# A change to a kernel

A Trainium2 kernel in Tile. Each change is traced through the code before it is run; then its result is given, and at the end why.

## The inputs

From the reference program:

~~~python
D_MODEL = 1024
BATCH = 1
SEQ = 128
DEPTH = 2
DEC_BATCH = 1
DEC_SEQ = 1024
PAST_LEN = 128
GRID_W = 64
MLA_HEADS = 8
Q_LORA = 256
KV_LORA = 128
QK_NOPE = 64
QK_ROPE = 32
V_HEAD = 64
QK_HEAD = QK_NOPE + QK_ROPE
MLA_W = MLA_HEADS * V_HEAD
CONV_W = 256
CONV_GROUPS = 4
RET_HEADS = 4
RET_DK = 64
RET_DV = 64
RET_W = RET_HEADS * RET_DV
RET_CHUNK = 128
MIX_W = MLA_W + CONV_W + RET_W
IN_COLS = Q_LORA + KV_LORA + QK_ROPE + 3 * CONV_W + 2 * RET_HEADS * RET_DK + 2 * RET_W
FFN_HIDDEN = ((8 * D_MODEL // 3 + 255) // 256) * 256
Q_BLOCK = 128
ROPE_THETA = 10000.0
EPS = 1e-6
kernel_name = "hybrid_mla_conv_retention_dit_step"
_drawn_inputs = setup_inputs
def setup_inputs(seed: int = 0) -> dict:
    key = jax.random.key(seed)
    ks = jax.random.split(key, 25)
    f32 = jnp.float32
    def nrm(k, shape, scale=1.0):
        return jax.random.normal(k, shape, f32) * scale
    def gain(k, shape):
        return 1.0 + 0.05 * jax.random.normal(k, shape, f32)
    p = 1.0 - jnp.power(2.0, -5.0 - jnp.arange(RET_HEADS, dtype=f32))
    decay_logit = jnp.log(p) - jnp.log1p(-p)
    return {
        "x_prompt": nrm(ks[0], (BATCH, SEQ, D_MODEL)),
        "x_sample": nrm(ks[1], (DEC_BATCH, DEC_SEQ, D_MODEL)),
        "cache_ckv": nrm(ks[2], (DEC_BATCH, DEPTH, PAST_LEN, KV_LORA)),
        "cache_kpe": nrm(ks[3], (DEC_BATCH, DEPTH, PAST_LEN, QK_ROPE)),
        "state_ret": nrm(ks[4], (DEC_BATCH, DEPTH, 2, RET_HEADS, RET_DK, RET_DV), 0.1),
        "c": nrm(ks[5], (DEC_BATCH, D_MODEL)),
        "c_ctx": nrm(ks[6], (D_MODEL,)),
        "ada_w": nrm(ks[7], (DEPTH, D_MODEL, 6 * D_MODEL), 0.3 * D_MODEL ** -0.5),
        "ada_b": nrm(ks[8], (DEPTH, 6 * D_MODEL), 0.01),
        "norm1_g": gain(ks[9], (DEPTH, D_MODEL)),
        "norm2_g": gain(ks[10], (DEPTH, D_MODEL)),
        "w_in": nrm(ks[11], (DEPTH, D_MODEL, IN_COLS), D_MODEL ** -0.5),
        "q_norm_g": gain(ks[12], (DEPTH, Q_LORA)),
        "kv_norm_g": gain(ks[13], (DEPTH, KV_LORA)),
        "w_q_up": nrm(ks[14], (DEPTH, Q_LORA, MLA_HEADS * QK_HEAD), Q_LORA ** -0.5),
        "w_kv_up": nrm(ks[15], (DEPTH, KV_LORA, MLA_HEADS * (QK_NOPE + V_HEAD)), KV_LORA ** -0.5),
        "q_head_norm_g": gain(ks[16], (DEPTH, QK_HEAD)),
        "k_head_norm_g": gain(ks[17], (DEPTH, QK_HEAD)),
        "conv_w": nrm(ks[18], (DEPTH, 3, CONV_W), 3 ** -0.5),
        "ret_decay_fwd": decay_logit[None, :] + nrm(ks[19], (DEPTH, RET_HEADS), 0.1),
        "ret_decay_bwd": decay_logit[None, :] + nrm(ks[20], (DEPTH, RET_HEADS), 0.1),
        "w_o": nrm(ks[21], (DEPTH, MIX_W, D_MODEL), MIX_W ** -0.5),
        "w_ffn_gate": nrm(ks[22], (DEPTH, D_MODEL, FFN_HIDDEN), D_MODEL ** -0.5),
        "w_ffn_up": nrm(ks[23], (DEPTH, D_MODEL, FFN_HIDDEN), D_MODEL ** -0.5),
        "w_ffn_down": nrm(ks[24], (DEPTH, FFN_HIDDEN, D_MODEL), FFN_HIDDEN ** -0.5),
    }
def setup_inputs(seed=0):
    import zlib
    import numpy as np
    out = dict(_drawn_inputs(seed))
    spreads = {}
    factors = {'cache_ckv': 8.0,
     'cache_kpe': 8.0,
     'state_ret': 8.0,
     'norm2_g': 4.689,
     'q_norm_g': 8.0,
     'q_head_norm_g': 8.0,
     'k_head_norm_g': 8.0}
    for name, (base, spread) in spreads.items():
        noise = np.random.default_rng([zlib.crc32(name.encode()), seed]).standard_normal(out[name].shape)
        drawn = base * np.exp(spread * noise) if base else spread * noise
        out[name] = __import__('jax').numpy.asarray(drawn.astype(out[name].dtype))
    for name, factor in factors.items():
        out[name] = (out[name] * factor).astype(out[name].dtype)
    return out
~~~

## The kernel

This version passes the check below. Parts that the changes do not touch are left out, as marked.

~~~python
from contextlib import ExitStack
import concourse.bass as bass
import concourse.tile as tile
from concourse import mybir
from concourse._compat import with_exitstack
F32 = mybir.dt.float32
F32R = mybir.dt.float32r
AF = mybir.ActivationFunctionType
ALU = mybir.AluOpType
AX = mybir.AxisListType
P = 128
L = 2
KD = 8
T = 1152
CH = 384
ORDER = (1, 2, 0)
HW = 288
HORDER = (1, 0)
NTT = 9
# ... lines 20 to 25 stand in the diff
IN_FM = ["rk0", "rk1", "rq0", "rq1", "rg0", "rg1", "q0", "q1", "kv",
         "gc0", "xi0", "gb0", "gc1", "xi1", "gb1"]
MAGIC = 0x5F3759DF
CT, CM, CB, RX = 0.7, 1.4, 0.7, 0.5
RA, RB, LEAD, GAP = 1.3, 0.7, 14, 5
def segs(c):
    if c == 0:
        return [(0, 128, 0), (128, 384, 1)]
    return [(c * CH, (c + 1) * CH, 1)]
def span(c):
    return (c * CH, CH) if isinstance(c, int) else c
def subs(w):
    return [min(o, w - P) for o in range(0, w, P)]
COLS = [[[(0, 64, 0, 0), (128, 352, 64, 1)], [(64, 128, 0, 0), (352, 576, 64, 1)]],
        [[(576, 864, 0, 1)], [(864, 1152, 0, 1)]]]
NSP = [[(0, 352), (352, 224)], [(576, 288), (864, 288)]]
class Net:
    def __init__(self, ctx, tc, a, o):
        self.tc, self.nc, self.a, self.o = tc, tc.nc, a, o
        pool = lambda n, **k: ctx.enter_context(tc.tile_pool(name=n, **k))
# ... lines 46 to 52 stand in the diff
        self.n = 0
        self.after = None
        self.fin = None
        self.ready = []
    def _nm(self, s):
        self.n += 1
        return f"{s}_{self.n}"
    def S(self, name, shape=(P, T), dt=F32):
        return self.sp.tile(list(shape), dt, tag="S", name=self._nm(name))
    def Tt(self, name, shape=(P, CH), dt=F32):
        return self.tp.tile(list(shape), dt, tag="T", name=self._nm(name))
    def sm(self, name, shape, dt=F32, bufs=2):
        return self.mp.tile(list(shape), dt, tag=name, name=self._nm(name), bufs=bufs)
    def C(self, name, shape, dt=F32):
        return self.cp.tile(list(shape), dt, tag=name, name=self._nm(name))
    def mm(self, shape=(P, CH)):
        return self.pm.tile(list(shape), F32, tag="mm", name=self._nm("mm"))
    def ax(self, shape=(P, 512)):
        return self.px.tile(list(shape), F32, tag="ax", name=self._nm("ax"))
    def order(self):
        q = []
# ... lines 74 to 86 stand in the diff
        a = self.a
        k, l = key[0], key[1]
        if k == "in":
            return a["w_in_fm"][l, key[2]], 1024
        if k == "woa":
# ... lines 92 to 109 stand in the diff
        for i in shape[1:]:
            n *= i
        names = "abc"[:len(shape) - 1]
        t = self.W()[:, :n]
        return t.rearrange(f"p ({' '.join(names)}) -> p {' '.join(names)}", **dict(zip(names[1:], shape[2:])))
# ... lines 115 to 142 stand in the diff
        with self.tc.issue_after(self.after):
            return self.nc.sync.dma_start(out=dst, in_=src)
    def W(self, dt=F32):
        return self.wp.tile([P, 1024], dt, tag="W", name=self._nm("W"), bufs=NW)
    def hilo(self, raw, hi, lo):
        self.nc.scalar.copy(hi, raw)
        self.nc.gpsimd.tensor_tensor(lo, raw, hi.bitcast(F32), op=ALU.subtract)
        return hi, lo
    def get(self, key, ahead=1):
        while not self.ready or (len(self.ready) <= ahead and self.qpos < len(self.queue)):
            self.prep_next()
        k, got = self.ready.pop(0)
        assert k == key, (k, key)
        return got
    def mm3(self, ps, terms, first=True, last=True):
        n = len(terms)
        for i, (wh, wl, xh, xl) in enumerate(terms):
            self.nc.tensor.matmul(ps, wh, xh, start=first and i == 0, stop=False)
            self.nc.tensor.matmul(ps, wh, xl, start=False, stop=False)
            self.nc.tensor.matmul(ps, wl, xh, start=False, stop=last and i == n - 1)
    def rsq(self, ms, shape):
        V = self.nc.vector
        y, t = self.sm("rsy", shape), self.sm("rst", shape)
        yi = y.bitcast(mybir.dt.int32)
        V.tensor_scalar(yi, ms.bitcast(mybir.dt.int32), 1, None, ALU.logical_shift_right)
        V.tensor_scalar(yi, yi, -1, MAGIC, ALU.mult, ALU.add)
        for _ in range(3):
            V.tensor_tensor(t, y, y, op=ALU.mult)
            V.scalar_tensor_tensor(t, t, -0.5, ms, ALU.mult, ALU.mult)
            V.scalar_tensor_tensor(y, t, 1.5, y, ALU.add, ALU.mult)
        return y
    def rms_cols(self, sqs, inv, heads=1):
        pc = self.ax((P, 3, heads))
        if heads == 1:
            for i, sq in enumerate(sqs):
                self.rms_sum(pc, sq, i == 0, i == len(sqs) - 1)
        else:
            for j in range(3):
                for i, sq in enumerate(sqs):
                    self.nc.tensor.matmul(pc[:, j, :], sq[:, j * P:(j + 1) * P], self.bsel,
                                          start=(i == 0), stop=(i == len(sqs) - 1))
        return self.rms_bcast(pc, inv)
    def rms_sum(self, pc, sq, first, last, t0=0):
        pc = pc.rearrange("p a b -> p (a b)")
        ss = subs(sq.shape[1])
        for j, o in enumerate(ss):
            self.nc.tensor.matmul(pc, sq[:, o:o + P], self.unit[:, t0 + j, :pc.shape[1]],
                                  start=first and j == 0, stop=last and j == len(ss) - 1)
    def rms_bcast(self, pc, inv):
        return self.rms_rows(self.rms_rsq(pc, inv), pc.shape[2])
    def rms_rsq(self, pc, inv):
        n = pc.shape[1] * pc.shape[2]
        ms = self.sm("rsm", (P, n))
        self.nc.vector.tensor_scalar(ms, pc.rearrange("p a b -> p (a b)"), inv, EPS, ALU.mult, ALU.add)
        return self.rsq(ms, (P, n))
    def rms_rows(self, y, heads=1, width=CH):
        nc = self.nc
        R = self.ax()[:, :width]
        if heads == 1:
            for j, o in enumerate(subs(width)):
                nc.tensor.matmul(R[:, o:o + P], y[:, j:j + 1].to_broadcast([P, P]), self.ident,
                                 start=True, stop=True)
            return R
        w = P // heads
        for j in range(3):
            for e in range(heads):
                i = j * heads + e
                nc.tensor.matmul(R[e * w:(e + 1) * w, j * P:(j + 1) * P], y[:, i:i + 1].to_broadcast([P, w]),
                                 self.ident, start=True, stop=True)
        return R
# ... lines 213 to 218 left out
        self.unit = self.C("unit", (P, 9, 9))
# ... lines 220 to 240 left out
    def ada_work(self, l, gs, slots=False):
        nc = self.nc
        for g in gs:
            ps = self.ax()
            for k in range(KD):
                ws = []
# ... lines 247 to 268 left out
        o, _ = VEC["sel"]
# ... lines 270 to 282 left out
    def ada_half(self, e, ks):
        nc = self.nc
        ws = []
# ... lines 286 to 289 left out
        self.after = i.ins
        return ws
    def ada_half_mm(self, ps, ws, ks=range(KD)):
# ... lines 293 to 297 left out
    def ada_half_cols(self, e, ps):
# ... lines 299 to 301 left out
        o, _ = VEC["sel2"]
# ... lines 303 to 307 left out
        hs = slice(4 * e, 4 * e + 4)
# ... lines 309 to 313 left out
    def tick(self, n=1):
        for _ in range(n):
            next(self.side, None)
    def norm_alloc(self, n=KD):
        hi = [self.S("hh", dt=F32R) for _ in range(n)]
        lo = [self.S("hl", dt=F32R) for _ in range(n)]
# ... lines 320 to 322 left out
        for _ in self.norm_sq_steps(x, c, out, engs):
            pass
        return out[0]
    def norm_sq_steps(self, x, c, out, engs=None):
        nc = self.nc
        t0, w = span(c)
        s = slice(t0, t0 + w)
        sqs = []
        for k in range(KD):
            t = self.Tt("sq", (P, w))
            nc.scalar.activation(t, x[k][:, s], AF.Square)
            if k < 2:
                sqs.append(t)
            else:
                (engs or (nc.vector, nc.gpsimd))[k % 2].tensor_tensor(sqs[k % 2], sqs[k % 2], t, op=ALU.add)
            if k == KD - 1:
                nc.vector.tensor_tensor(sqs[0], sqs[0], sqs[1], op=ALU.add)
                out.append(sqs[0])
            yield
    def norm_sum(self, sq):
        pc = self.ax((P, len(subs(sq.shape[1])), 1))
        self.rms_sum(pc, sq, True, True)
        return pc
# ... lines 346 to 349 left out
    def norm_apply(self, *args):
        for _ in self.norm_apply_steps(*args):
            pass
    def norm_apply_steps(self, l, w, x, h, c, y, ks=range(KD)):
        nc = self.nc
        s = slice(c * CH, (c + 1) * CH)
        for k in ks:
            t = self.Tt("xn")
            lo = h[1][k]
            for t0, t1, i in segs(c):
                A, B = self.ab[l][:, w, k, i:i + 1], self.mod[l][:, 3 * w, k, i:i + 1]
                r = slice(t0 - c * CH, t1 - c * CH)
                d = slice(t0, t1)
                nc.vector.scalar_tensor_tensor(t[:, r], x[k][:, d], A, y[:, r], ALU.mult, ALU.mult)
                nc.scalar.activation(h[0][k][:, d], t[:, r], AF.Identity, bias=B)
                if k % 2:
                    nc.scalar.activation(t[:, r], t[:, r], AF.Identity, bias=B)
                else:
                    nc.vector.scalar_tensor_tensor(lo[:, d], t[:, r], B, h[0][k][:, d].bitcast(F32), ALU.add, ALU.subtract)
            if k % 2:
                nc.gpsimd.tensor_tensor(lo[:, s], t, h[0][k][:, s].bitcast(F32), op=ALU.subtract)
            yield
    def fm(self, w, x, nk, c, ps, k0=0, k1=None):
# ... lines 373 to 382 left out
        V = nc.vector
        V.tensor_scalar(A, x, -1.0, None, ALU.mult)
        V.tensor_tensor(A, A, x, op=ALU.max)
# ... lines 386 to 389 left out
        V.tensor_tensor(Cc, Cc, Dd, op=ALU.mult)
        for _ in range(3):
# ... lines 392 to 394 left out
        V.tensor_tensor(Cc, Cc, Dd, op=ALU.mult)
        V.tensor_tensor(Dd, Cc, Cc, op=ALU.mult)
# ... lines 397 to 400 left out
        V.tensor_tensor(E, E, Cc, op=ALU.mult)
# ... lines 402 to 423 left out
        o, _ = VEC["kidx"]
# ... lines 425 to 431 left out
    def retention(self, l, rq, rk, rv, rg, mix):
# ... lines 433 to 475 left out
        for c in range(3):
            n0 = max(3 * c, 1)
# ... lines 478 to 508 left out
            cs = slice(c * CH, (c + 1) * CH)
            for p in range(2):
                sq = self.Tt("rsq")
# ... lines 512 to 518 left out
    def in_start(self, l):
        nc, a = self.nc, self.a
        R = {}
        tw = R["tw"] = []
        for k0 in range(0, KD, 3):
            n = min(3, KD - k0)
            view = lambda t: t[:, :n * 288].rearrange("p (a b) -> p a b", a=n)
            raw, hi, lo = view(self.W()), view(self.W(F32R)), view(self.W(F32R))
            nc.sync.dma_start(out=raw, in_=a["w_in_tm"][l, :, k0:k0 + n, :])
            tw.append(self.hilo(raw, hi, lo))
        kpe = R["kpe"] = self.sm("kpe", (P, 10, 32), bufs=1)
        nc.sync.dma_start(out=kpe[:, 9, :], in_=a["kpe_ctx"][l])
        rvt = [self.S("rv", (P, 9, P)) for _ in range(2)]
        R["rvt"] = rvt
        R["rv"] = lambda n, h: rvt[h // 2][:, n, h % 2 * 64:h % 2 * 64 + 64]
        return R
# ... lines 535 to 561 left out
    def in_first(self, x, ya, R, load_x):
# ... lines 563 to 575 left out
        for n, ps in zip(tms, pt):
            self._tm(ps, h, sl(n), R["tw"], half[0])
        for _ in range(2):
            self.rk_tiles(0, R)
        pr = [self.ax()[:, :CH] for _ in range(2)]
        sb = self.norm_sq(x, b, [nc.vector] * 2)
        self.fm(R["wrk"][0], h, KD, a, pr[0], 0, 4)
        yb = self.rms_rsq(self.norm_sum(sb), 1.0 / 1024)
        self.fm(R["wrk"][1], h, KD, a, pr[1], 0, 4)
        yb = self.rms_rows(yb)
# ... lines 586 to 598 left out
        for n, ps in zip(tms, pt):
            self._tm(ps, h, sl(n), R["tw"], half[1])
            self.tm_out(R, n, ps)
        sc = self.norm_sq(x, c)
        head = lambda c, i: self.in_chunk(0, h, R, c, i)
# ... lines 604 to 612 left out
    def in_proj(self, l, h, R, ticks):
# ... lines 614 to 622 left out
        yc = {}
        for i in range(2, len(IN_FM)):
# ... lines 625 to 639 left out
            for c in range(3):
                cs = slice(c * CH, (c + 1) * CH)
# ... lines 642 to 696 left out
    def _tm(self, ps, h, s, tw, ks=range(KD)):
# ... lines 698 to 703 left out
    def conv_u(self, gc, u, ps, c):
        cs = slice(c * CH, (c + 1) * CH)
# ... lines 706 to 708 left out
        o, _ = VEC["conv"]
# ... lines 710 to 715 left out
        self.nc.scalar.activation(hi, ps, AF.Copy, scale=g)
        self.nc.vector.scalar_tensor_tensor(lo, ps, g, hi.bitcast(F32), ALU.mult, ALU.subtract)
    def lat_sum(self, ps, pc, first, last, t0, more=None):
        sq = self.Tt("lsq")
# ... lines 720 to 723 left out
    def kv_scale(self, l, R, pc):
# ... lines 725 to 731 left out
        y2 = R["kvs2"] = self.sm("kvs2", (P, 10), bufs=1)
        nc.vector.tensor_tensor(y2, ys, ys, op=ALU.mult)
# ... lines 734 to 738 left out
    def mla_tables(self, l, R):
        nc, a = self.nc, self.a
        raw = self.Tt("cctx", (P, P))
# ... lines 742 to 744 left out
        nc.vector.tensor_tensor(cl, raw, ch.bitcast(F32), op=ALU.subtract)
        R["cctx"] = (ch, cl)
        cs = self.Tt("cossin", (P, 2, 8, 16))
        nc.sync.dma_start(out=cs, in_=a["rope"])
        o, _ = VEC["grope"]
# ... lines 750 to 762 left out
        nc.vector.reduce_sum(sk, t, axis=AX.X)
# ... lines 764 to 784 left out
    def pair_weights(self, l, p, R):
        if ("w", p) not in R:
            raw = self.W()[:, :640]
# ... lines 788 to 791 left out
    def pair_prep(self, l, p, R):
# ... lines 793 to 803 left out
        ssq = self.sm("ssq", (P, 4, 10))
# ... lines 805 to 810 left out
        for t in range(10):
# ... lines 812 to 831 left out
            sq = self.Tt("sqj", (P, 2, 96))
# ... lines 833 to 838 left out
        V = nc.vector
# ... lines 840 to 846 left out
        for b in range(2):
            self.rope(q[b][:, :, :, 64:96], R["rtab"][:, :, 4 * b:4 * b + 4])
            t0, n = 1 + 4 * b, 4 + b
# ... lines 850 to 863 left out
        nc, V = self.nc, self.nc.vector
        pr, prv, r = R["pr", p]
        at = self.attn_tile(p, R)
# ... lines 867 to 879 left out
        ps = self.ax((P, 2, P))
# ... lines 881 to 883 left out
        V.reduce_max(m, ps, axis=AX.X)
# ... lines 885 to 905 left out
        o, _ = VEC["ghead"]
# ... lines 907 to 913 left out
        for src, hi, lo, g, nt in ((k, kh, kl, gk, 9), (q, qh, ql, gq, 8)):
# ... lines 915 to 935 left out
        nc.vector.reduce_max(mn, mx, axis=AX.X)
# ... lines 937 to 939 left out
        o, _ = VEC["eye8"]
# ... lines 941 to 992 left out
        at = self.attn_tile(h // 2, R)
        b = 64 * (h % 2)
        pd = self.ax()
        for qc in range(2):
# ... lines 997 to 1003 left out
        for qc in range(2):
# ... lines 1005 to 1009 left out
    def attention(self, l, R, x):
# ... lines 1011 to 1031 left out
        hs, ps = heads(), pairs()
# ... lines 1033 to 1056 left out
        for _ in ps:
            pass
    def mix_load(self, mix, js, A):
        for j in js:
            while mix[j] is None:
                yield
            raw = self.S("mr")
            self.nc.sync.dma_start(out=raw, in_=mix[j])
            hi, lo = self.S("mh", dt=F32R), self.S("ml", dt=F32R)
            for c in range(3):
                s = slice(c * CH, (c + 1) * CH)
                self.nc.scalar.copy(hi[:, s], raw[:, s])
                self.nc.vector.tensor_tensor(lo[:, s], raw[:, s], hi[:, s].bitcast(F32), op=ALU.subtract)
            A[0].append(hi)
            A[1].append(lo)
            yield
    def resid(self, x, m, ps, l, j, c):
        for t0, t1, i in segs(c):
            self.nc.vector.scalar_tensor_tensor(
                x[m][:, t0:t1], ps[:, t0 - c * CH:t1 - c * CH], self.mod[l][:, j, m, i:i + 1], x[m][:, t0:t1],
                ALU.mult, ALU.add)
    def w_o(self, l, R, x):
        A = R["A"]
        for m in range(KD):
            w = self.get(("woa", l, m))
            for c in range(3):
                ps = self.mm()
                self.fm(w, A, 6, c, ps)
                self.resid(x, m, ps, l, 2, c)
                self.finish()
        last = []
        for t in (R["attn", 2], R["attn", 3]):
            hi, lo = self.S("mh", dt=F32R), self.S("ml", dt=F32R)
            for c in range(3):
                s = slice(c * CH, (c + 1) * CH)
                self.nc.scalar.copy(hi[:, s], t[:, s])
                self.nc.vector.tensor_tensor(lo[:, s], t[:, s], hi[:, s].bitcast(F32), op=ALU.subtract)
            last.append((hi, lo))
        ws = [self.get(("wob", l, j), ahead=0) for j in range(2)]
        return lambda H: self.rows_tail(l, 2, x, H, [(ws, lambda jj, c, H: tuple(
            t[:, H * 2 * HW + c * HW:H * 2 * HW + (c + 1) * HW] for t in last[jj]))], False)
    def resid_half(self, x, m, ps, l, j, H, c, paired):
        if paired:
            cols = COLS[H][c]
        else:
            a = 2 * HW * H + HW * c
            cols = [(0, P, 0, 0), (P, HW, P, 1)] if a == 0 else [(a, a + HW, 0, 1)]
        for t0, t1, p0, i in cols:
            self.nc.vector.scalar_tensor_tensor(
                x[m][:, t0:t1], ps[:, p0:p0 + t1 - t0], self.mod[l][:, j, m, i:i + 1], x[m][:, t0:t1],
                ALU.mult, ALU.add)
    def rows_tail(self, l, j, x, H, groups, paired, out=None):
        for gi, (ws, act) in enumerate(groups):
            for m in range(KD):
                d = slice(m * P, (m + 1) * P)
                for c in range(2):
                    ps = self.mm((P, HW))
                    terms = []
                    for jj, w in enumerate(ws):
                        xh, xl = act(jj, c, H)
                        terms.append((w[0][:, d], w[1][:, d], xh, xl))
                    self.mm3(ps, terms)
                    self.resid_half(x, m, ps, l, j, H, c, paired)
                if out is not None and gi == len(groups) - 1:
                    s = slice(2 * HW * H, 2 * HW * (H + 1))
                    self.nc.sync.dma_start(out=out[:, m, s], in_=x[m][:, s])
# ... lines 1123 to 1156 stand in the diff
            yield
    def half_rsq(self, H, sqs):
        out = []
        for n, sq in enumerate(sqs):
            y = self.rms_rsq(self.norm_sum(sq), 1.0 / 1024)
            k = self.sm(f"yh{H}{n}", (P, 3), bufs=1)
            self.nc.vector.tensor_copy(k[:, :y.shape[1]], y)
            out.append(k)
        return out
    def half_apply(self, l, x, H, ys, h):
        nc = self.nc
        R = [self.rms_rows(y, 1, w) for y, (_, w) in zip(ys, NSP[H])]
        ab, mod = self.ab[l][:, 1], self.mod[l][:, 3]
        for kp in range(4):
            b = self.S("hb", (P, 4, HW))
            for e in range(2):
                k = kp + 4 * e
                for c in range(2):
                    for t0, t1, p0, i in COLS[H][c]:
                        n = 0 if t1 <= NSP[H][1][0] else 1
                        o = t0 - NSP[H][n][0]
                        nc.vector.scalar_tensor_tensor(b[:, (1 - c, 2 + c)[e], p0:p0 + t1 - t0], x[k][:, t0:t1],
                                                       ab[:, k, i:i + 1], R[n][:, o:o + t1 - t0], ALU.mult, ALU.mult)
                v = b[:, 2 * e:2 * e + 2]
                for lo, hi, i in ((0, 64, 0), (64, HW, 1)) if H == 0 else ((0, HW, 1),):
                    nc.scalar.activation(v[:, :, lo:hi], v[:, :, lo:hi], AF.Identity, bias=mod[:, k, i:i + 1])
            t = self.S("ht", (P, 4, HW))
            B12, B11, B21, B22 = (b[:, i] for i in range(4))
            V = nc.vector
            V.tensor_tensor(t[:, 0], B12, B11, op=ALU.subtract)
            V.tensor_tensor(t[:, 1], B22, t[:, 0], op=ALU.subtract)
            V.tensor_tensor(t[:, 2], B22, B12, op=ALU.subtract)
            V.tensor_tensor(t[:, 3], B21, t[:, 1], op=ALU.subtract)
            th, tl = self.hilo(t, self.S("hth", (P, 4, HW), F32R), self.S("htl", (P, 4, HW), F32R))
            if kp % 2 == 0:
                X, Y, Z = (self.S(n, (P, 4, HW), F32R) for n in ("hx", "hy", "hz"))
# ... lines 1193 to 1197 left out
            for i0, i1, hi, lo in cuts:
                nc.scalar.copy(hi, b[:, i0:i1])
                V.tensor_tensor(lo, b[:, i0:i1], hi.bitcast(F32), op=ALU.subtract)
            ops = {f"T{i + 1}": (th[:, i], tl[:, i]) for i in range(4)}
            for n, (xh, ih), (xl, il) in zip(("B11", "B21", "B22"), bh, bl):
                ops[n] = (xh[:, ih], xl[:, il])
            h.append(ops)
            yield
    def gate_up(self, W, h, first=False):
# ... lines 1207 to 1213 stand in the diff
        def p7(ps):
            add(t7, u2, ps)
            add(c22, t5, ps)
        todo = [("A11", "B11", p1), ("A12", "B21", lambda ps: add(c11, m1, ps)), ("S2", "T2", lambda ps: add(u2, m1, ps)),
                ("S1", "T1", lambda ps: add(t5, u2, ps)), ("S3", "T3", p7), ("S4", "B22", lambda ps: add(c12, t5, ps)),
                ("A22", "T4", lambda ps: add(c21, t7, ps))]
        n = 4 if first else 1
        for i0 in [0] + list(range(n, 7)):
            some = todo[i0:i0 + (n if i0 == 0 else 1)]
            ps = [(self.mm if (i0 + i) % 2 else self.ax)((P, HW)) for i in range(len(some))]
            for k in range(4):
                d = slice(k * P, (k + 1) * P)
                for p, (a, b, _) in zip(ps, some):
# ... lines 1227 to 1268 stand in the diff
        for _ in ga:
# ... lines 1270 to 1297 stand in the diff
        self.consts()
        self.ada_start()
        x = [self.S("x") for _ in range(KD)]
        def load_x(c):
            s = slice(c * CH, (c + 1) * CH)
            for k in range(KD):
                self.load(x[k][:, s], a["xT"][:, k, s])
        load_x(ORDER[0])
        self.side = iter(())
        y = self.norm_scale(self.norm_sq(x, ORDER[0]))
        ya = self.S("ya", (P, CH))
        nc.scalar.copy(ya, y)
        w0 = self.ada_half(0, range(4))
        self.R = self.in_start(0)
# ... lines 1312 to 1315 left out
        tail = None
        spill = a["xT"]
        for l in range(L):
            if l == 0:
                self.side = self.ada_work(0, (1, 2))
            else:
                for _ in self.side:
                    pass
            R = self.R
            R["rk"] = []
            if l == 0:
                h = self.in_first(x, ya, R, load_x)
            else:
                h = self.norm_alloc()
                self.boundary(tail, l, x, h, lambda c, i: self.in_chunk(l, h, R, c, i))
                spill = self.tc.dram_tile([P, KD, T], F32, name="xspill")
                for k in range(KD):
                    nc.sync.dma_start(out=spill[:, k, :], in_=x[k])
            self.after = None
            self.in_proj(l, h, R, 2 if l == 0 else 0)
            for _ in self.side:
                pass
            self.attention(l, R, x)
# ... lines 1339 to 1345 stand in the diff
      ("conv", 6, L), ("decay", 8, L), ("ada_b", 48, L), ("cond", 16, 1), ("sel", 8, 1), ("sel2", 4, 1), ("kidx", 2, 1), ("eye8", 8, 1)]
VEC, _o = {}, 0
for _n, _c, _k in _W:
    VEC[_n] = (_o, _c)
    _o += _c * _k
NVEC = _o
@with_exitstack
def trunk(ctx: ExitStack, tc: tile.TileContext, a, o):
    Net(ctx, tc, a, o).run()
def host_arrays(i):
    import numpy as np
    g = {k: np.asarray(v) for k, v in i.items()}
    out = {}
    def cont(x):
        return np.ascontiguousarray(x)
    def ktiles(w):
        return w.reshape(w.shape[0] // P, P, w.shape[1]).transpose(1, 0, 2)
    xs = np.concatenate([g["x_prompt"][0], g["x_sample"][0]], axis=0)
    out["xT"] = cont(xs.T.reshape(KD, P, T).transpose(1, 0, 2))
    perm = np.concatenate([np.arange(0, 8), np.arange(16, 24), np.arange(8, 16), np.arange(24, 32)])
# ... lines 1366 to 1368 left out
    out["w_in_fm"] = cont(np.stack([np.stack([ktiles(w[l][:, off[n]:off[n] + P]).reshape(P, KD * P) for n in IN_FM])
                                    for l in range(L)]))
    tmc = np.concatenate([384 + perm, np.arange(1696, 1952)])
    out["w_in_tm"] = cont(np.stack([ktiles(w[l][:, tmc]) for l in range(L)]))
    hperm = np.concatenate([np.arange(64), 64 + perm])
    qkv = []
    for l in range(L):
        row = []
        for p in range(4):
            cq = np.concatenate([(2 * p + j) * 96 + hperm for j in range(2)])
            ck = np.concatenate([(2 * p + j) * 128 + np.arange(64) for j in range(2)]
                                + [(2 * p + j) * 128 + 64 + np.arange(64) for j in range(2)])
            row.append(np.concatenate([ktiles(g["w_q_up"][l][:, cq]).reshape(P, 384), g["w_kv_up"][l][:, ck]], axis=1))
        qkv.append(np.stack(row))
    out["w_qkv"] = cont(np.stack(qkv))
    rows = np.concatenate([np.arange(512, 768), np.arange(768, 1024), np.arange(0, 256)])
    out["w_oa"] = cont(np.stack([np.stack([ktiles(g["w_o"][l][rows][:, m * P:(m + 1) * P]).reshape(P, 6 * P)
                                           for m in range(KD)]) for l in range(L)]))
    out["w_ob"] = cont(g["w_o"][:, 256:512, :].reshape(L, 2, P, 1024))
    for n in ("gate", "up"):
# ... lines 1389 to 1395 stand in the diff
    out["state_ret"] = cont(g["state_ret"][0].transpose(0, 1, 3, 2, 4))
    f32 = np.float32
    cols = []
    def cl(x, n):
        cols.append(x.reshape(L * n, P).T)
    cl(g["norm1_g"], 8)
    cl(g["norm2_g"], 8)
    cl(g["q_norm_g"], 2)
    cl(g["kv_norm_g"], 1)
    gh = np.ones((P, L, 2), f32)
    gh[0:64, :, 0] = g["q_head_norm_g"][:, 0:64].T
    gh[0:64, :, 1] = g["k_head_norm_g"][:, 0:64].T
    cols.append(gh.reshape(P, L * 2))
    gr = np.stack([g["q_head_norm_g"][:, 64 + perm], g["k_head_norm_g"][:, 64 + perm]], axis=1)
    cols.append(np.broadcast_to(gr.reshape(1, L * 64), (P, L * 64)))
    cols.append(g["conv_w"].reshape(L, 3, 2, P).transpose(3, 0, 1, 2).reshape(P, L * 6))
    dec = np.stack([g["ret_decay_fwd"], g["ret_decay_bwd"]], axis=1)
    cols.append(np.broadcast_to(dec.reshape(1, L * 8), (P, L * 8)))
    cols.append(g["ada_b"].reshape(L * 48, P).T)
    cols.append(np.stack([g["c_ctx"], g["c"][0]]).reshape(2, KD, P).transpose(2, 1, 0).reshape(P, 16))
    sel = np.zeros((P, 8), f32)
    for j in range(8):
        sel[32 * (j // 2) + j % 2, j] = 1.0
    cols.append(sel)
    cols.append(sel[:, 0:4] + sel[:, 4:8])
    idx = np.arange(P, dtype=f32)
    cols.append(np.stack([127 - idx, idx], axis=1))
    eye = np.zeros((P, 8), f32)
    eye[:8] = np.eye(8, dtype=f32)
    cols.append(eye)
    out["vecs"] = cont(np.concatenate(cols, axis=1))
    out["ident"] = np.eye(P, dtype=f32)
    kk, qq = idx[:, None], idx[None, :]
    out["ret_tab"] = cont(np.stack([np.abs(qq - kk), (qq >= kk).astype(f32), (kk >= qq).astype(f32),
                                    np.broadcast_to(qq + 1, (P, P)), np.broadcast_to(128 - qq, (P, P))],
                                   axis=1).astype(f32))
    pos = np.arange(1024)
    freqs = np.power(f32(10000.0), -np.arange(0, 16, 2, dtype=f32) / f32(16))
    ang = np.concatenate([(pos // 64).astype(f32)[:, None] * freqs, (pos % 64).astype(f32)[:, None] * freqs], axis=1)
    ang = ang.reshape(8, P, 16).transpose(1, 0, 2)
    out["rope"] = cont(np.stack([np.cos(ang), np.sin(ang)], axis=1).astype(f32))
    return out
_OUTS = {"yT": (P, KD, T), "ckv": (L, P, P), "kpe": (L, P, 32), "state": (L, P, 4, 64)}
def kernel(**inputs):
# ... lines 1440 to 1442 left out
    from concourse.bass_utils import run_bass_kernel_spmd as _run
# ... lines 1444 to 1455 left out
    inv = _np.concatenate([_np.arange(0, 8), _np.arange(16, 24), _np.arange(8, 16), _np.arange(24, 32)])
# ... lines 1457 to 1461 left out
~~~

## The check

Each version is built for the chip and then run in the instruction-level simulator with its race detector on. The run must end, and the outputs must be finite and agree with the reference within bounds. A version can fail by a data race, a semaphore race, a deadlock, NaN or inf, wrong values, a read of memory that it has not written, or a refusal by the build. The simulator fills memory that was never written with NaN and refuses most reads of bytes that still belong to an earlier tile. Tile gives a tile its slot at its first write; tiles of one tag take their slots in the order in which the code first writes them, while other ready work may be reordered; a deadlock over slots is found when the kernel is built. The race detector takes semaphore waits and drains, with what follows from them, as order. Queue order serves between TensorE's matmuls and transposes, except in the row-tile case below; on another engine it does not order a compute instruction's write after an earlier compute instruction's read, whatever the distance. It also counts as data races, when nothing orders them, two engines on one PSUM bank and 32-partition quadrant, reads included; two matmuls from different row tiles of one tiling mode into one bank and quadrant; and two Pool instructions in which different Q7 cores both read or both write the same 16 partitions, the cores being counted from each operand's start partition. A wait on an engine's compute instruction covers its earlier compute instructions. Most reads of SBUF or PSUM bytes last written under another tensor's name are refused, padding included.

## Change 1, to the kernel above

~~~diff
--- before.py
+++ after.py
@@ -20,6 +20,8 @@
 NH = 8
 HID = 22
 NP = HID // 2
+DOWN = ((2, 3, 4, 5, 6), (7, 8, 9, 10, 11), (12, 13, 14, 15), (16, 17, 18, 19, 20), (21, 0, 1))
+CORD = (2, 1, 0)
 EPS = 1e-6
 SCALE = 96.0 ** -0.5
 NS, NW = 32, 12
@@ -46,7 +48,7 @@
         self.cp = pool("const", bufs=1)
         self.sp = pool("slots", bufs=NS)
         self.wp = pool("weights", bufs=2)
-        self.tp = pool("temps", bufs=9)
+        self.tp = pool("temps", bufs=8)
         self.mp = pool("small", bufs=2)
         self.pm = pool("ps_mm", bufs=3, space=bass.MemoryType.PSUM)
         self.px = pool("ps_ax", bufs=5, space=bass.MemoryType.PSUM)
@@ -74,13 +76,7 @@
         for l in range(L):
             q += [("in", l, i) for i in range(len(IN_FM))]
             q += [("woa", l, m) for m in range(8)] + [("wob", l, j) for j in range(2)]
-            for H in HORDER:
-                for p in range(NP):
-                    q += [("unit", l, H, "gate", p)]
-                    if 0 < p < NP - 1:
-                        q += [("dn", l, H, p - 1)]
-                    q += [("unit", l, H, "up", p)]
-                q += [("dn", l, H, NP - 2), ("dn", l, H, NP - 1)]
+            q += [("dn", l, g, m) for g in list(range(len(DOWN))) + [len(DOWN) - 1] for m in range(KD)]
         self.queue = q
         self.qpos = 0
     def wsrc(self, key):
@@ -92,18 +88,17 @@
             return a["w_oa"][l, key[2]], 768
         if k == "wob":
             return a["w_ob"][l, key[2]], 1024
+        if k == "dn":
+            n = len(DOWN[key[2]]) * P
+            c = sum(map(len, DOWN[:key[2]])) * KD * P + key[3] * n
+            return a["w_down"][l, :, c:c + n], n
         raise KeyError(key)
     def prep_next(self):
         if self.qpos >= len(self.queue):
             return
         key = self.queue[self.qpos]
         self.qpos += 1
-        if key[0] == "unit":
-            got = self.prep_unit(key[1], key[3], key[4])
-        elif key[0] == "dn":
-            got = [self.split(self.a["w_down"][key[1], 2 * key[3] + j], 1024) for j in range(2)]
-        else:
-            got = self.split(*self.wsrc(key))
+        got = self.split(*self.wsrc(key))
         self.ready.append((key, got))
     def Wv(self, shape):
         n = 1
@@ -115,28 +110,39 @@
     def split(self, src, n):
         raw = self.W()[:, :n]
         self.load(raw, src)
+        if n <= 512:
+            w = self.W(F32R)
+            return self.hilo(raw, w[:, :n], w[:, 512:512 + n])
         return self.hilo(raw, self.W(F32R)[:, :n], self.W(F32R)[:, :n])
-    def prep_unit(self, l, name, p):
+    def prep_unit(self, l, name, p, W):
         V = self.nc.vector
-        r1, r2 = (self.S("raw", (P, 1024)) for _ in range(2))
-        for j, r in enumerate((r1, r2)):
-            self.load(r, self.a["w_" + name][l, 2 * p + j])
-        a, b = slice(0, 512), slice(512, 1024)
-        s1, s2, s3, s4 = (self.Tt("ws", (P, 512)) for _ in range(4))
-        V.tensor_tensor(s1, r2[:, a], r2[:, b], op=ALU.add)
-        V.tensor_tensor(s2, s1, r1[:, a], op=ALU.subtract)
-        V.tensor_tensor(s3, r1[:, a], r2[:, a], op=ALU.subtract)
-        V.tensor_tensor(s4, r1[:, b], s2, op=ALU.subtract)
-        W = {}
-        hi, lo = self.hilo(r1, self.W(F32R), self.W(F32R))
-        W["A11"], W["A12"] = (hi[:, a], lo[:, a]), (hi[:, b], lo[:, b])
-        for n1, n2, x1, x2 in (("S1", "S2", s1, s2), ("S3", "S4", s3, s4)):
-            hi, lo = self.W(F32R), self.W(F32R)
-            W[n2] = self.hilo(x2, hi[:, b], lo[:, b])
-            W[n1] = self.hilo(x1, hi[:, a], lo[:, a])
-        w = self.W(F32R)
-        W["A22"] = self.hilo(r2[:, b], w[:, a], w[:, b])
-        return W
+        t = lambda: self.Tt("r", (P, 512))
+        (a1, b1), (a2, b2) = ((t(), t()) for _ in range(2))
+        for j, r in enumerate(((a1, b1), (a2, b2))):
+            for i in range(2):
+                self.load(r[i], self.a["w_" + name][l, 2 * p + j][:, 512 * i:512 * i + 512])
+        def op(n, raw):
+            w = self.W(F32R)
+            W[n] = self.hilo(raw, w[:, 0:512], w[:, 512:1024])
+        op("A11", a1)
+        yield
+        op("A12", b1)
+        yield
+        s = t()
+        V.tensor_tensor(s, a2, b2, op=ALU.add)
+        op("S1", s)
+        yield
+        V.tensor_tensor(a2, a1, a2, op=ALU.subtract)
+        V.tensor_tensor(s, s, a1, op=ALU.subtract)
+        op("S2", s)
+        yield
+        op("S3", a2)
+        yield
+        V.tensor_tensor(b1, b1, s, op=ALU.subtract)
+        op("S4", b1)
+        yield
+        op("A22", b2)
+        yield
     def load(self, dst, src):
         if self.after is None:
             return self.nc.sync.dma_start(out=dst, in_=src)
@@ -1123,34 +1129,40 @@
                 yield
     def boundary(self, tail, l, x, h, head):
         inv = 1.0 / 1024
-        y2 = self.y2
-        n2 = self.norm_apply_steps(l, 0, x, h, 2, self.rms_rows(y2))
-        sb, sc = [], []
-        qb, qc = self.norm_sq_steps(x, 1, sb), self.norm_sq_steps(x, 0, sc)
-        for i, _ in enumerate(tail):
-            if i % 2:
-                next(n2, None)
-            if i >= KD:
-                next(qb, None)
-                next(qc, None)
-        for _ in n2:
+        a, b, c = CORD
+        sa, sb, sc = [], [], []
+        qa, qb, qc = (self.norm_sq_steps(x, i, o) for i, o in ((a, sa), (b, sb), (c, sc)))
+        na = iter(())
+        for i, m in tail:
+            if i == a:
+                next(qa)
+                continue
+            next(qb)
+            next(qc)
+            if m == 0:
+                y = self.rms_rsq(self.norm_sum(sa[0]), inv)
+            elif m == 1:
+                na = self.norm_apply_steps(l, 0, x, h, a, self.rms_rows(y))
+            else:
+                next(na)
+        for _ in na:
             pass
-        y1 = self.rms_rsq(self.norm_sum(sb[0]), inv)
-        head(2, 0)
-        y1 = self.rms_rows(y1)
-        head(2, 1)
-        self.norm_apply(l, 0, x, h, 1, y1)
-        head(2, 2)
-        y0 = self.rms_rsq(self.norm_sum(sc[0]), inv)
-        head(2, 3)
-        y0 = self.rms_rows(y0)
-        head(1, 0)
-        head(1, 1)
-        self.norm_apply(l, 0, x, h, 0, y0)
-        head(1, 2)
-        head(1, 3)
+        yb = self.rms_rsq(self.norm_sum(sb[0]), inv)
+        head(a, 0)
+        yb = self.rms_rows(yb)
+        head(a, 1)
+        self.norm_apply(l, 0, x, h, b, yb)
+        head(a, 2)
+        yc = self.rms_rsq(self.norm_sum(sc[0]), inv)
+        head(a, 3)
+        yc = self.rms_rows(yc)
+        head(b, 0)
+        head(b, 1)
+        self.norm_apply(l, 0, x, h, c, yc)
+        head(b, 2)
+        head(b, 3)
         for i in range(4):
-            head(0, i)
+            head(c, i)
     def half_sq(self, x, H, out):
         g = [self.norm_sq_steps(x, s, out) for s in NSP[H]]
         for _ in zip(*g):
@@ -1207,7 +1219,8 @@
         nc, V = self.nc, self.nc.vector
         out = self.S("gu", (P, 4, HW))
         c11, c12, c21, c22 = (out[:, i] for i in range(4))
-        m1, u2, t5, t7 = (self.Tt("u", (P, HW)) for _ in range(4))
+        u = [self.Tt("u", (P, 2, HW)) for _ in range(2)]
+        m1, u2, t5, t7 = (u[i // 2][:, i % 2] for i in range(4))
         add = lambda o, x, ps: V.tensor_tensor(o, x, ps, op=ALU.add)
         def p1(ps):
             nc.scalar.copy(m1, ps)
@@ -1227,42 +1240,113 @@
                     self.mm3(p, [(W[a][0][:, d], W[a][1][:, d], *h[k][b])], k == 0, k == 3)
             for p, (_, _, done) in zip(ps, some):
                 done(p)
-            self.tick()
-        return out
-    def mixer_half(self, l, x, H, h, out=None):
-        gs = {}
-        def group(p, ahead=1):
-            ws = self.get(("dn", l, H, p), ahead)
-            gh, gl = gs.pop(p)
-            return ws, lambda jj, c, H: (gh[:, 2 * jj + c], gl[:, 2 * jj + c])
-        for p in range(NP):
-            g = self.gate_up(self.get(("unit", l, H, "gate", p)), h, p == 0)
-            self.nc.scalar.activation(g, g, AF.Silu)
-            if 0 < p < NP - 1:
-                for _ in self.rows_tail(l, 5, x, H, [group(p - 1)], True):
+            for _ in some:
+                yield None
+        yield out
+    def hidden(self, l, hs, units, prep, beside, gd):
+        nc = self.nc
+        prods = [(u, n) for u in range(len(units)) for n in ("gate", "up")]
+        g = {}
+        for i, (u, n) in enumerate(prods):
+            p, halves = units[u]
+            W, nxt = prep[i][0], prep[i + 1][1] if i + 1 < len(prods) else iter(())
+            side = beside.get(u, iter(()))
+            t = 0
+            for _ in prep[i][1]:
+                pass
+            for H in halves:
+                for o in self.gate_up(W, hs[H], i == 0):
+                    if o is not None:
+                        break
+                    t += 1
+                    if t % len(halves) == 0:
+                        next(nxt, None)
+                    if t % 3 == 0 or u:
+                        next(side, None)
+                if n == "gate":
+                    nc.scalar.activation(o, o, AF.Silu)
+                    g[H] = o
+                    continue
+                v = g.pop(H)
+                for jj in range(2):
+                    s = slice(2 * jj, 2 * jj + 2)
+                    nc.vector.tensor_tensor(v[:, s], v[:, s], o[:, s], op=ALU.mult)
+                if p not in gd:
+                    gd[p] = self.tc.dram_tile([P, 2, T], F32, name=self._nm("gd"))
+                if H == 0:
+                    w = v.rearrange("p (j c) n -> p j c n", j=2)
+                    for t0, n0, p0 in ((0, 64, 0), (128, 224, 64)):
+                        for jj in range(2):
+                            d = gd[p][:, jj, t0:t0 + 2 * n0].rearrange("p (c n) -> p c n", c=2)
+                            nc.sync.dma_start(out=d, in_=w[:, jj, :, p0:p0 + n0])
+                else:
+                    nc.sync.dma_start(out=gd[p][:, :, 576:1152], in_=v.rearrange("p (j c) n -> p j (c n)", j=2))
+            if n == "up":
+                for _ in side:
                     pass
-            u = self.gate_up(self.get(("unit", l, H, "up", p)), h)
-            self.nc.vector.tensor_tensor(g, g, u, op=ALU.mult)
-            gs[p] = hi, lo = [self.S("gs", (P, 4, HW), F32R) for _ in range(2)]
-            self.nc.scalar.copy(hi, g)
-            self.nc.vector.tensor_tensor(lo, g, hi.bitcast(F32), op=ALU.subtract)
+            if i == len(prods) - 2:
+                self.prep_next()
+    def g_load(self, gd, tiles, out, chunks):
+        nc = self.nc
+        for t in tiles:
+            raw = self.S("gr")
+            nc.sync.dma_start(out=raw, in_=gd[t // 2][:, t % 2, :])
+            hi, lo = self.S("gh", dt=F32R), self.S("gl", dt=F32R)
+            out.append((hi, lo))
+            for s in [slice(c * CH, (c + 1) * CH) for c in chunks] or [slice(0, T)]:
+                nc.scalar.copy(hi[:, s], raw[:, s])
+                nc.vector.tensor_tensor(lo[:, s], raw[:, s], hi[:, s].bitcast(F32), op=ALU.subtract)
+            yield
+    def down(self, l, x, gd, first, out):
+        g = first
+        for gi in range(len(DOWN) - 1):
+            nxt = []
+            ld = self.g_load(gd, DOWN[gi + 1], nxt, ())
+            for m in range(KD):
+                w = self.get(("dn", l, gi, m), ahead=2)
+                for c in range(3):
+                    self.down_mm(l, x, w, g, m, c)
+                    self.tick(2)
+                next(ld, None)
+            for _ in ld:
+                pass
+            g = nxt
         def tail():
-            for p in (NP - 2, NP - 1):
-                yield from self.rows_tail(l, 5, x, H, [group(p)], True, out if p == NP - 1 else None)
+            for cs in (CORD[:1], CORD[1:]):
+                for m in range(KD):
+                    w = self.get(("dn", l, len(DOWN) - 1, m), ahead=1 if cs[0] == CORD[0] or m < KD - 2 else 0)
+                    for c in cs:
+                        self.down_mm(l, x, w, g, m, c)
+                        if out is not None:
+                            s = slice(c * CH, (c + 1) * CH)
+                            self.nc.sync.dma_start(out=out[:, m, s], in_=x[m][:, s])
+                    yield cs[0], m
         return tail()
+    def down_mm(self, l, x, w, g, m, c):
+        ps = self.mm()
+        s = slice(c * CH, (c + 1) * CH)
+        self.mm3(ps, [(w[0][:, j * P:(j + 1) * P], w[1][:, j * P:(j + 1) * P], hi[:, s], lo[:, s])
+                      for j, (hi, lo) in enumerate(g)])
+        self.resid(x, m, ps, l, 5, c)
     def mixer(self, l, x, o_tail):
         a, b = HORDER
-        out = self.o["yT"] if l == L - 1 else None
         sa, sb = [], []
         for _ in zip(o_tail(a), self.half_sq(x, a, sa)):
             pass
-        ha, hb = [], []
+        hs = {a: [], b: []}
         qb = self.half_sq(x, b, sb)
+        units = [(0, (a,))] + [(p, (a, b)) for p in range(1, NP)] + [(0, (b,))]
+        prep = []
+        for p, _ in units:
+            for n in ("gate", "up"):
+                W = {}
+                prep.append((W, self.prep_unit(l, n, p, W)))
         for m, _ in enumerate(o_tail(b)):
+            next(prep[0][1], None)
             if m == 1:
                 ya = self.half_rsq(a, sa)
             if m == 2:
-                ga = self.half_apply(l, x, a, ya, ha)
+                ga = self.half_apply(l, x, a, ya, hs[a])
             if m > 2:
                 next(ga, None)
             next(qb)
@@ -1270,28 +1354,20 @@
             pass
         for _ in qb:
             pass
+        yb = self.half_rsq(b, sb)
+        xd = self.tc.dram_tile([P, KD, T], F32, name=self._nm("xmid"))
+        for k in range(KD):
+            self.nc.sync.dma_start(out=xd[:, k, :], in_=x[k])
+        gd = {}
+        first = []
+        ld = self.g_load(gd, DOWN[0], first, CORD)
+        self.hidden(l, hs, units, prep, {0: self.half_apply(l, x, b, yb, hs[b]), len(units) - 1: ld}, gd)
+        x = [self.S("x") for _ in range(KD)]
+        for k in range(KD):
+            self.nc.sync.dma_start(out=x[k], in_=xd[:, k, :])
         if l + 1 < L:
             self.side = self.ada_work(l + 1, range(3))
-        yb = self.half_rsq(b, sb)
-        tail = self.mixer_half(l, x, a, ha, out)
-        gb = self.half_apply(l, x, b, yb, hb)
-        sq = []
-        q2 = self.norm_sq_steps(x, 2, sq) if l + 1 < L else iter(())
-        for i, _ in enumerate(tail):
-            if i % 4 == 0:
-                next(gb)
-            if i >= KD:
-                next(q2, None)
-        for _ in gb:
-            pass
-        if l + 1 < L:
-            y = self.rms_rsq(self.norm_sum(sq[0]), 1.0 / 1024)
-            self.y2 = self.sm("y2", (P, 3), bufs=1)
-            self.nc.vector.tensor_copy(self.y2, y)
-        tail = self.mixer_half(l, x, b, hb, out)
-        if l + 1 < L:
-            self.R = self.in_start(l + 1)
-        return tail
+        return x, self.down(l, x, gd, first, self.o["yT"] if l == L - 1 else None)
     def run(self):
         nc, a = self.nc, self.a
         self.order()
@@ -1339,7 +1415,9 @@
             x = [self.S("x") for _ in range(KD)]
             for k in range(KD):
                 nc.sync.dma_start(out=x[k], in_=spill[:, k, :])
-            tail = self.mixer(l, x, self.w_o(l, R, x))
+            x, tail = self.mixer(l, x, self.w_o(l, R, x))
+            if l + 1 < L:
+                self.R = self.in_start(l + 1)
         for _ in tail:
             pass
 _W = [("norm1", 8, L), ("norm2", 8, L), ("q_norm", 2, L), ("kv_norm", 1, L), ("ghead", 2, L), ("grope", 64, L),
@@ -1389,7 +1467,8 @@
         w = g["w_ffn_" + n]
         out["w_" + n] = cont(np.stack([np.stack([ktiles(w[l][:, t * P:(t + 1) * P]).reshape(P, KD * P)
                                                  for t in range(HID)]) for l in range(L)]))
-    out["w_down"] = cont(g["w_ffn_down"].reshape(L, HID, P, 1024))
+    wd = g["w_ffn_down"].reshape(L, HID, P, KD, P)
+    out["w_down"] = cont(np.concatenate([wd[:, list(t)].transpose(0, 2, 3, 1, 4).reshape(L, P, -1) for t in DOWN], axis=2))
     out["ada_w"] = cont(g["ada_w"].reshape(L, KD, P, 3, 4, 512).transpose(0, 3, 1, 2, 4, 5))
     out["ckv_ctx"] = cont(g["cache_ckv"][0].transpose(0, 2, 1))
     out["kpe_ctx"] = cont(g["cache_kpe"][0][:, :, perm])
~~~

### Trace

1. The hunks in order.
- Constants: `DOWN` (22 hidden tiles in five groups) and `CORD`.
- Pool "temps" (tag "T"): `bufs=9` to `bufs=8`.
- `order`, `wsrc`, `prep_next`: the queue holds only split items, with `("dn", l, g, m)` slices.
- `split`: one W tile holds hi and lo when `n <= 512`. `prep_unit` becomes a generator with four "T" loads, a fifth "T" tile `s`, and seven W tiles.
- `boundary`: follows `CORD` and norms chunk 2 from the tail.
- `gate_up`: two (P, 2, 288) "T" tiles replace four (P, 288), and it yields.
- `hidden`, `g_load`, `down`, `down_mm`: new; g goes through DRAM tiles `gd`, x through `xmid`.
- `mixer`: steps `prep[0][1]` inside `o_tail(b)`.
- `run`: takes x back and calls `in_start` after the mixer. `w_down` gets a new host layout.

2. Space. In the printed lines the widest "T" tile was (P, 512), 2048 bytes, and is now (P, 2, 288), 2304 bytes. 9 × 2048 = 18432 and 8 × 2304 = 18432, so the pool does not grow. S and W keep their counts and sizes.

3. `gd` layout. For H = 0, `COLS[0]` puts tokens 0:64 and 128:352 in c = 0, and 64:128 and 352:576 in c = 1. The store with `(0, 64, 0)` covers 0:128 as c by 64; `(128, 224, 64)` covers 128:576 as c by 224. Both match. For H = 1 the destination 576:1152 is c by 288, as `COLS[1]`. The index `2 * jj + c` of the removed `group` equals "(j c)". Dim 0 is the partition on the SBUF side throughout.

4. Is `gd` complete before it is read? `DOWN[0]` is tiles 2..6, p = 1..3, stored in units 1..3, while `g_load` is first stepped in unit 11. p = 0 gets columns 576:1152 in unit 0 and 0:576 in unit 11. Tile 0 is loaded only inside `down`, later. The DRAM tile accesses are tracked, so the read waits for the stores.

5. S slots (32) in `hidden`. Each half's operands take th and tl four times and X, Y, Z twice, 14 slots. Unit 0, during "up": ha 14, two gu tiles, hb after kp = 1 at 7 (5 + 2), x 4 left: 27. At kp = 2 `b` makes 28, x[2] and x[6] go (26), t 27, four more 31 (Z is first written at kp = 3); then b and t go, 29. At kp = 3: 30, 28, 29, 32, then 30. Middle units: 28 plus gate a, gate b, up a = 31. Unit 11: 14 + 2 + 15 at most. These fit, narrowly, as far as the printed lines show (the `cuts` lines are left out).

6. W slots (12). During `o_tail(b)` the two wob pairs hold 4 and `prep[0]` takes 7, giving 11. With two halves `nxt` steps at t = 2, 4, 6, so 7 + 3 = 10, and the second half then frees A11 and A12 onward. That fits too.

7. "T" slots (8) during `o_tail(b)`. Can the new interleaving need a ninth? With a = 1 and b = 0, `half_sq(x, a, sa)` has finished and left its two `sqs[0]` tiles in `sa`, one per span; they live until `half_rsq(a, sa)`.
- m = 0: `next(prep[0][1], None)` runs to its first yield. `(a1, b1), (a2, b2)` are all loaded, so four tiles are written. Live: 2 + 4 = 6. Then `next(qb)` steps both spans of `NSP[0]`, k = 0, and each writes and keeps a "sq" tile. Live: 8.
- m = 1: `op("A12", b1)` writes no "T" tile. `half_rsq` consumes `sa`: 6. `next(qb)`, k = 1, `if k < 2: sqs.append(t)`: two more kept. Live: 8, namely a1, b1, a2, b2 and four running squares.
- m = 2: `s = t()` followed by `V.tensor_tensor(s, a2, b2, op=ALU.add)`. This is the first write of a ninth tile.

8. Could one of the eight be released before that write?
- a1 is read later by `V.tensor_tensor(s, s, a1, op=ALU.subtract)`, which needs s.
- b1 is read by `V.tensor_tensor(b1, b1, s, op=ALU.subtract)`, which needs s.
- b2 is an input of the add that writes s.
- a2 is an input of that add as well, and `V.tensor_tensor(a2, a1, a2, ...)` must come after it.
- The four squares are used at k = 2..7. Each of those steps first writes a fresh `t = self.Tt("sq", (P, w))` of the same tag, which comes after s in code order and would also find no slot. Their final read is later still: `half_rsq(b, sb)`, or the joining add at k = 7.
All eight releases sit behind s or behind a later "T" tile.

9. Is the step rate right? `rows_tail` yields at the m level, eight times for its single group, so m = 0, 1, 2 are separate trips. `half_sq` yields once per `zip` trip, which advances both spans. The `ahead=0` fetch leaves `ready` empty and allocates no "T" tile. `rms_rsq` and the `yh` copies use the small pool. Nothing printed reduces the count, and any older "T" tile still alive would only worsen it.

10. Could the scheduler avoid it by reordering? First writes within a tag keep code order: a1, b1, a2, b2, sq, sq, sq, sq, s. The two squares of k = 1 cannot be held back behind s. The cycle is therefore present on every schedule, first at l = 0.

11. "T" in `hidden`, for completeness: two `u` tiles plus at most five of `prep_unit` is 7, within 8.

12. `boundary`. The tail yields (2, m) for 8 trips, giving `qa` its 8 steps, then (1, m). `next(na)` runs for m = 2..7, six of eight steps, and the loop after it ends the rest. S there, in code order: x 8, h 12, last group 6 = 26 in the tail, then x 8, h 16, rvt 2, rk 2 = 28. It fits.

13. Down weights. Each `DOWN` group is written on the host as (m, j, column), and `c = sum(...) * KD * P + key[3] * n` agrees. For group 2 (four tiles, n = 512), `w[:, 512:512 + n]` stays within 1024.

14. Weighing. Values, layouts, S and W hold on the printed lines. The certain fault is the ninth "T" tile at m = 2 of `o_tail(b)`, with eight live tiles that cannot be released first. A wait of this kind over slots is found when the kernel is built, before any data moves. The forecast is a deadlock.

Verdict before the run: it deadlocks (chance of passing: 5 in 100).

### Result

The version deadlocked.

~~~text
DeadlockException: Deadlock detected!
Tile ssq_3110_18991 (needed by I-18992, InstMemset from kernel.py::811) is waiting for a slot of tag 'ssq' of pool 'small' (bufs=2); all of that tag's slots are held by ssq_2839_17468, ssq_2973_18384.
Tile r_1314_6996 (needed by I-6997, InstTensorTensor from kernel.py::132) is waiting for a slot of tag 'T' of pool 'temps' (bufs=8); all of that tag's slots are held by r_1290_6898, r_1291_6899, r_1292_6900, r_1293_6901, sq_1295_6909, sq_1296_6911, sq_1310_6975, sq_1311_6977.
If the tiles on a line above must be live at the same time, raise bufs= for their tag or give some of them another tag.
  line 1531, in kernel: with _tile.TileContext(nc) as tc:
~~~

## Trying a fix

Steps 7 and 8 found it: `r_1314` is `s`; `r_1290` to `r_1293` and four `sq` tiles hold tag "T". The squares' next `t` needs a ninth slot too, so the loads themselves must wait: `hidden` already drains `prep[0][1]` after `half_rsq(b, sb)`. The `ssq` line likely follows.

~~~diff
--- before.py
+++ after.py
@@ -1343,5 +1343,4 @@
                 prep.append((W, self.prep_unit(l, n, p, W)))
         for m, _ in enumerate(o_tail(b)):
-            next(prep[0][1], None)
             if m == 1:
                 ya = self.half_rsq(a, sa)
~~~

In `o_tail(b)` the "T" count becomes at most two finished squares, four running ones and one fresh `t`, so seven. `hidden` then starts with five `prep_unit` tiles, and two `u` tiles make seven again. W still holds 4 + 7 = 11 at most there. The patch adds no tile. The risk lies in what the deadlock hid: S reaches exactly 32 in unit 0, and the omitted `ada_work` and `cuts` lines may add to it. Chance of passing: 66 in 100.

The patched version passed the check.

The run confirms that with the step gone the build finds no cycle and the check passes; the patched version was not run on a chip. The patch cures the fault for the check. It gives up the overlap of `prep[0]` with `o_tail(b)`. "must wait" is too strong. By the count, the loads could stay if `prep_unit` formed its sums in its own four tiles with no fifth tile `s`, since a1 could then be released for the squares' next `t`. The `ssq` wait went as well, though the patch touches nothing of that tag, so it did follow from the "T" wait. The lines that link the two are left out.

## Why change 1 failed

The rule comes from the stated Tile rules: a tile takes its slot at its first write, and tiles of one tag are first written in code order. When all slots are held, some holder must be releasable without the waiting first write or a later one of that tag.

Before the change, `get` ran `prep_unit` whole from `mixer_half`, after `half_sq` on half b had ended and `half_rsq(b, sb)` stood in the code. The wob fetch used `ahead=0`, so no unit was prepared earlier, and its raw tiles lay in S.

On a chip. The build stops while the instructions are being ordered, so no program exists and nothing reaches a chip.

The trace in hindsight. The forecast was right and its cause is the real one. Steps 7 and 8 decided it, and both hold. The result settles step 9's open doubt about older "T" tiles: none is among the holders. It also bears out step 10, since ordering found no way round. The `ssq` wait was not foreseen; the lines around that tile are left out. Step 5 rests partly on the left-out `cuts` lines, and the S, W and "T" counts elsewhere are consistent with the pass of the patched version.

To carry over. When a helper becomes a generator stepped inside another loop, count the live tiles of their shared tag at each trip. At each new first write past the limit, check that some holder can be released without another first write of that tag.
